# A change to a kernel

A Trainium2 kernel in raw Bass. Each change is traced through the code before it is run; then its result is given, and at the end why.

## The inputs

From the reference program:

~~~python
D_MODEL = 1024
BATCH = 1
SEQ = 256
DEPTH = 2
N_A = DEPTH // 2
N_B = DEPTH - N_A
H_A = 16
NOPE_A = 64
ROPE_A = 32
V_A = 64
Q_LORA = 768
KV_LORA = 256
WIDTH_A = H_A * V_A
QBLOCK = 128
H_B = 16
HD_B = 64
WIDTH_B = H_B * HD_B
MOBA_BLOCK = 256
MOBA_TOPK = 3
QCHUNK = 8
THETA = 10000.0
LN_EPS = 1e-5
RMS_EPS = 1e-6
ALPHA = (2 * DEPTH) ** 0.25
BETA = (8 * DEPTH) ** (-0.25)
DEPTH_2 = 1
EPS = 1e-6
GRID_W = 64
D_MIX = D_MODEL
GLA_HEADS = 4
GLA_DK = 64
GLA_DV = 128
GLA_KEY_WIDTH = GLA_HEADS * GLA_DK
GLA_WIDTH = GLA_HEADS * GLA_DV
GLA_GATE_RANK = 16
GLA_GATE_NORM = 16.0
GLA_CHUNK = 64
ATT_HEADS = 8
ATT_KV_HEADS = 2
ATT_HEAD_DIM = 64
ATT_WIDTH = ATT_HEADS * ATT_HEAD_DIM
ATT_KV_WIDTH = ATT_KV_HEADS * ATT_HEAD_DIM
Q_BLOCK = 128
ROPE_THETA = 10000.0
N_GROUPS = 8
EXPERTS_PER_GROUP = 8
N_EXPERTS = N_GROUPS * EXPERTS_PER_GROUP
TOP_K = 2
D_EXPERT = 512
MOE_BLOCK = 128
D_IN = 2336
_drawn_inputs = setup_inputs
def setup_inputs(seed=0):
    out = dict(first_inputs(seed))
    for name, value in second_inputs(seed + 1).items():
        if name != "x":
            out[name + "_2"] = value
    return out
def setup_inputs(seed=0):
    import zlib
    import numpy as np
    out = dict(_drawn_inputs(seed))
    spreads = {}
    factors = {'mla_q_norm': 8.0,
     'mla_kv_norm': 8.0,
     'gla_up_fwd_bias_2': 3.324,
     'gla_up_bwd_bias_2': 2.951,
     'gla_out_gain_2': 6.815,
     'q_norm_gain_2': 3.028,
     'k_norm_gain_2': 4.171,
     'att_out_gain_2': 3.177,
     'norm2_gain_2': 2.891,
     'b_group_2': 6.954,
     'b_expert_2': 8.0,
     'final_gain_2': 2.834}
    for name, (base, spread) in spreads.items():
        noise = np.random.default_rng([zlib.crc32(name.encode()), seed]).standard_normal(out[name].shape)
        drawn = base * np.exp(spread * noise) if base else spread * noise
        out[name] = __import__('jax').numpy.asarray(drawn.astype(out[name].dtype))
    for name, factor in factors.items():
        out[name] = (out[name] * factor).astype(out[name].dtype)
    return out
~~~

## The kernel

This version passes the check below. Parts that the changes do not touch are left out, as marked.

~~~python
from contextlib import ExitStack
import numpy as np
import concourse.bass as bass
from concourse import mybir
ALU = mybir.AluOpType
ACT = mybir.ActivationFunctionType
AX = mybir.AxisListType
F32 = mybir.dt.float32
F32R = mybir.dt.float32r
BF16 = mybir.dt.bfloat16
I32 = mybir.dt.int32
P = 128
D = 1024
SEQ = 256
TILES = SEQ // P
KD = D // P
# ... lines 17 to 31 left out
NG, EPG = 8, 8
NE = NG * EPG
FE = 512
SLOTS = 32
GROUP = 4
ROUNDS = NE // GROUP
PASSES = SEQ // SLOTS
BIG = 1e30
RING = 6
FRONT = 4
FRONT_SLOT = (4, 0, 2, 3)
SLOT = 4096
LAG = 2
BLOCKS = (
# ... lines 46 to 55 left out
JOBS = []
# ... lines 57 to 66 left out
JOB = {job: n for n, job in enumerate(JOBS)}
def block_of(job):
    name, b, _ = job
    first = min(i for i, x in enumerate(BLOCKS) if x[0] == name)
# ... lines 71 to 110 left out
    src, dst = i[:, None], i[None, :]
# ... lines 112 to 129 left out
    at, out = 0, {}
# ... lines 131 to 134 left out
def build(nc, t):
    where, const_cols = const_layout()
    with ExitStack() as ctx:
        def sb(name, shape, dt=F32):
            return ctx.enter_context(nc.sbuf_tensor(name, shape, dt))
        def sem(name):
            return ctx.enter_context(nc.semaphore(name))
        bank = [ctx.enter_context(nc.psum_tensor(f"bank{i}", [P, 512], F32)) for i in range(8)]
# ... lines 143 to 153 left out
        ring = sb("ring", [P, RING, SLOT])
        ring_lo = shared("ring_lo", [P, RING, SLOT], ring_at)
        consts = sb("consts", [P, const_cols])
        res = sb("res", [P, TILES, D])
# ... lines 158 to 162 left out
        spare = sb("spare", [P, 2, SLOT])
        def within_spare(name, shape, at, dt=F32):
# ... lines 165 to 179 left out
        early_down = nc.alloc_sbuf_tensor_at("early_down", [P, SLOT], F32, offset=val_at)
# ... lines 181 to 185 left out
        tmp = sb("tmp", [P, 2, 1024])
        small = sb("small", [P, 512])
# ... lines 188 to 194 left out
        router_b = sb("router_b", [P, NG + NE])
        pick_gain = sb("pick_gain", [P, KD])
        rank = sb("rank", [P, TILES, NE])
        gates = sb("gates", [P, TILES, NE])
        largest = sb("largest", [P, 1], I32)
        def const(name):
            a, n = where[name]
            return consts[:, a:a + n]
        ident = const("ident")
# ... lines 204 to 226 left out
        final_row = tmp[:, 1, :]
        extra = qk.rearrange("p (m n) -> p m n", m=2)
        picked = expert_area[:, 0:1024].rearrange("p (c s) -> p c s", c=KD)
        weighted = expert_area[:, 1280:1536].rearrange("p (t s) -> p t s", t=2)
        back = expert_area[:, 1536:1792]
        act_g = expert_area[:, 1792:1920]
        hidden = expert_area[:, 1920:2048]
        unused = consts[:, where["cum_fwd"][0]:where["iota"][0]]
        expert_out = unused[:, 0:1024]
        hidden_t = unused[:, 1024:1152]
# ... lines 237 to 239 left out
        top1, best1, top1_negative, top2, best2, ratio = (small[:, a:a + 2] for a in (168, 170, 172, 174, 176, 178))
        share, share1, share2 = (small[:, a:a + 2] for a in (180, 182, 184))
        logits = small[:, 0:2 * (NG + NE)].rearrange("p (t n) -> p t n", t=TILES)
        routing = tmp[:, 0, :].rearrange("p (t n) -> p t n", t=TILES)
# ... lines 244 to 255 stand in the diff
        ident_landed = sem("ident_landed")
        consts_landed = sem("consts_landed")
        gains_landed = sem("gains_landed")
        ln_landed = sem("ln_landed")
        row_landed = sem("row_landed")
# ... lines 261 to 267 left out
        proj_in_sbuf = sem("proj_in_sbuf")
# ... lines 269 to 308 left out
        routed_ready = sem("routed_ready")
        logits_in_psum = sem("logits_in_psum")
# ... lines 311 to 324 stand in the diff
        picked_in_psum = sem("picked_in_psum")
        picked_ready = sem("picked_ready")
        back_in_psum = sem("back_in_psum")
        back_ready = sem("back_ready")
        hidden_in_psum = sem("hidden_in_psum")
        silu_done = sem("silu_done")
        hidden_ready = sem("hidden_ready")
        hidden_t_in_psum = sem("hidden_t_in_psum")
        hidden_t_ready = sem("hidden_t_ready")
        down_in_psum = sem("down_in_psum")
        down_drained_act = sem("down_drained_act")
        down_drained_dve = sem("down_drained_dve")
        last_landed = [sem(f"last_landed{i}") for i in range(4)]
        last_weighted_ready = sem("last_weighted_ready")
        last_back_in_psum = sem("last_back_in_psum")
# ... lines 340 to 349 stand in the diff
        out_stored = sem("out_stored")
# ... lines 351 to 353 left out
        for name, n in (("x", 4), ("gains", 1), ("latents", 4), ("q_a", 8), ("k_a", 8), ("att_a", 32), ("o_a", 4),
                        ("x1", 4), ("k_b", 4), ("q_b", 4), ("att_b", 32), ("o_b", 4), ("u", 4),
# ... lines 356 to 361 stand in the diff
        OUT0 = {"a": 0, "b": 4, "g": 8}
# ... lines 363 to 401 left out
        def _(sp):
            sp.dma_start(consts[:, 0:P], t["consts"][:, 0:P]).then_inc(ident_landed, 16)
# ... lines 404 to 428 left out
            for b, (name, kc, first, n) in enumerate(BLOCKS):
# ... lines 430 to 435 left out
                dst = ring[:, slot_of(b), 0:kc * n].rearrange("p (c n) -> p c n", c=kc)
# ... lines 437 to 442 left out
            def gate_or_up(name, e, dst, signal):
                src = t[name][0, bass.ds(e, 1)].rearrange("e (p c) f -> p (e c f)", c=KD)
                sp.dma_start(dst, src).then_inc(signal, 16)
            def down(e, dst, signal):
                src = t["w_down_2"][0, bass.ds(e, 1)].rearrange("e (a p k) n -> p (e a) (k n)", a=2, k=2)
                sp.dma_start(dst.rearrange("p (a n) -> p a n", a=2), src).then_inc(signal, 16)
            def load_expert(e, parity, gate_up_free, down_free):
                gate_up_free()
                for k, name in enumerate(("w_gate_2", "w_up_2")):
                    gate_or_up(name, e, ring[:, 3 * parity + k, :], gate_up_landed[parity])
                down_free()
                down(e, ring[:, 5 - 3 * parity, :], down_landed[parity])
            def projected(name, b):
                sp.wait_ge(proj_in_psum, JOB[name, b, TILES - 1] + 1)
            def hidden_taken(count):
                return lambda: sp.wait_ge(hidden_in_psum, count)
            def down_taken(count):
                return lambda: sp.wait_ge(down_in_psum, count)
            def load_further_experts(first, rounds, before=0):
                with sp.Fori(0, rounds) as r:
                    for i in range(GROUP):
                        taken = before + first + GROUP * r + (GROUP - 1 + i)
                        load_expert(GROUP * r + (first + GROUP + i), i % 2, hidden_taken(taken), down_taken(taken))
            def load_last_expert():
                e = NE - 1
                gate_up = ring[:, 3:5, :].rearrange("p m (c f) -> p m c f", c=KD)
                hidden_taken(e - 1)()
                src = t["w_gate_2"][0, e].rearrange("(p c) f -> p c f", c=KD)
                sp.dma_start(gate_up[:, 0], src).then_inc(last_landed[0], 16)
                src = t["w_up_2"][0, e].rearrange("(p c) f -> p c f", c=KD)
                for half in range(2):
                    at = slice(4 * half, 4 * half + 4)
                    sp.dma_start(gate_up[:, 1, at], src[:, at]).then_inc(last_landed[half], 16)
                down_taken(e - 1)()
                src = t["w_down_2"][0, e].rearrange("(a p k) n -> a p (k n)", a=2, k=2)
                for half in range(2):
                    sp.dma_start(ring[:, 2, 2048 * half:2048 * half + 2048], src[half]).then_inc(
                        last_landed[2 + half], 16)
            def load_first_experts():
# ... lines 482 to 487 left out
                sp.wait_ge(decay_in_psum, 2)
                sp.wait_ge(gqa_ready, 2)
                gate_or_up("w_up_2", 3, spare[:, 1, :], first_gate_up_landed[3])
                sp.wait_ge(gla_summed, 2)
                down(2, early_down[:], first_down_landed[2])
                gate_or_up("w_up_2", 1, extra[:, 1, :], first_gate_up_landed[1])
                sp.wait_ge(scores_in_psum, UNIT0["g"] + UNITS_G)
                gate_or_up("w_gate_2", 1, extra[:, 0, :], first_gate_up_landed[1])
                sp.wait_ge(gla_gated, 2)
                sp.wait_ge(out_in_psum, OUT0["g"] + TILES)
                gate_or_up("w_gate_2", 3, spare[:, 0, :], first_gate_up_landed[3])
                projected("w_out_2", 0)
# ... lines 500 to 522 stand in the diff
            load_last_expert()
            sp.wait_ge(routing_ready, 1)
            most = sp.value_load(largest[0:1, 0:1], min_val=0, max_val=SEQ)
            with sp.If(most > SLOTS):
# ... lines 527 to 530 left out
            for n in range(4):
                tile, half = n // 2, slice(512 * (n % 2), 512 * (n % 2) + 512)
                sp.wait_ge(out_ready, n + 1)
                sp.dma_start(t["out"][0, tile * P:(tile + 1) * P, half], wide[:, tile, half]).then_inc(out_stored, 16)
            sp.wait_ge(out_stored, 16 * 4)
        @block.gpsimd
        def _(pool):
# ... lines 538 to 553 left out
            def zero_other_heads():
                pool.wait_ge(proj_in_psum, JOB["moba_w_in", 0, 1] + 1)
# ... lines 556 to 572 left out
        def _(act):
# ... lines 574 to 587 left out
            def load_row(dst, src, signal):
                act.dma_start(dst, src.rearrange("(a n) -> a n", a=1).to_broadcast([P, src.shape[0]])).then_inc(
                    signal, 16)
# ... lines 591 to 600 left out
            def link(ins):
                chain[0] += 1
                ins.then_inc(act_chain, 1)
                act.wait_ge(act_chain, chain[0])
# ... lines 605 to 763 left out
            act.wait_ge(proj_in_sbuf, JOB["moba_w_o", 1, 1] + 1)
# ... lines 765 to 772 left out
            for tile in range(TILES):
# ... lines 774 to 777 left out
                nc.scalar.activation(log, log, ACT.Ln, bias=const("ones")[:, 0:1]).then_inc(decay_log, 1)
            for tile in range(TILES):
# ... lines 780 to 782 left out
                nc.scalar.mul(gla_qk[:, tile, GW:512], src[:, GW:512], norm1(tile)).then_inc(proj_in_sbuf, 1)
            for tile in range(TILES):
# ... lines 785 to 797 left out
                nc.scalar.mul(val[:, tile, 0:512], src[:], norm1(tile)).then_inc(proj_in_sbuf, 1)
                if tile == 0:
                    split_hi(block_of(("w_in_2", 4, 0)), 0)
            for tile in range(TILES):
                src = start_job(("w_in_2", 4, tile))
                nc.scalar.activation(gate[:, tile, 0:512], src[:], ACT.Silu, scale=norm1(tile)).then_inc(
                    proj_in_sbuf, 1)
            nc.scalar.activation(small[:, 194:195], const("ones")[:, 0:1], ACT.Exp)
            for tile in range(TILES):
                act.wait_ge(gla_intra, tile + 1)
                nc.scalar.copy(wide[:, tile, 0:512], proj_bank[tile][:]).then_inc(gla_copied, 1)
# ... lines 809 to 815 stand in the diff
                n, a, _ = RSQRT[f"norm2t{tile}"]
                act.wait_ge(rsqrt_done, n + 1)
                nc.scalar.mul(routed[:, tile].rearrange("p c k -> p k c"),
                              res[:, tile, :].rearrange("p (k c) -> p k c", c=KD), rstd[:, a:a + 1]).then_inc(
                    routed_ready, 1)
            for tile in range(TILES):
                act.wait_ge(tops_ready, tile + 1)
                nc.scalar.activation(g_exp[:, tile, :], logits[:, tile, 0:NG], ACT.Exp,
                                     bias=g_negative[:, tile:tile + 1], accum_out=g_sum[:, tile:tile + 1])
                nc.scalar.activation(ratio[:, tile:tile + 1], top2[:, tile:tile + 1], ACT.Exp,
# ... lines 826 to 837 stand in the diff
                        silu_gate(base + r, i)
                        drain_down(base + r, i)
# ... lines 840 to 855 stand in the diff
                                            accum_out=small[:, 144 + half:145 + half])
            last.then_inc(final_squared, 1)
        @block.vector
        def _(dve):
            chain = [0]
            def link(ins):
                chain[0] += 1
                ins.then_inc(dve_chain, 1)
                dve.wait_ge(dve_chain, chain[0])
# ... lines 865 to 874 left out
            def drain(dst, gain=None, rows=P, width=512):
# ... lines 876 to 948 left out
            for k in range(2):
# ... lines 950 to 952 left out
                for tile in range(TILES):
# ... lines 954 to 956 left out
                    for x in range(2):
                        dst = rope_g[:, 2 * k + 1, at].rearrange("p (d two) -> p d two", two=2)[:, :, x]
# ... lines 959 to 1229 left out
            for n, (way, step) in enumerate(KV_ORDER):
                chunk = step if way == 0 else NCHUNK - 1 - step
                src = sum_bank[n % 4][:].rearrange("p (a e) -> p a e", a=2)
                dst = state_of(way, step)
# ... lines 1234 to 1244 left out
            for tile in range(TILES):
                for way in range(2):
                    mask = const("cum_fwd" if way == 0 else "cum_bwd")[:, P:2 * P].bitcast(I32)
                    for odd in range(2):
# ... lines 1249 to 1251 left out
                        dst = masked[:, way, :].rearrange("p (a o s) -> p a o s", a=2, o=2)[:, :, odd, :]
# ... lines 1253 to 1280 left out
            def add_output(tile, half):
                n = JOB["w_out_2", half, tile]
                at = slice(512 * half, 512 * half + 512)
                dve.wait_ge(proj_in_psum, n + 1)
                nc.vector.tensor_tensor(res[:, tile, at], res[:, tile, at], proj_bank[n % 2][:], ALU.add).then_inc(
# ... lines 1286 to 1292 left out
            def descending(n):
                return const("desc")[:, NE - n:NE]
            def choose(tile):
                at = slice(tile, tile + 1)
# ... lines 1297 to 1304 stand in the diff
                link(nc.vector.tensor_reduce(g_best[:, at], g_work[:, tile, :], AX.X, ALU.max))
                link(nc.vector.tensor_scalar(g_low[:, tile, :], g_work[:, tile, :], g_best[:, at], BIG, ALU.is_equal,
# ... lines 1307 to 1320 left out
                nc.vector.scalar_tensor_tensor(chosen[:, tile, :], work2[:, tile, :], best2[:, at], hot1[:, tile, :],
                                               ALU.is_equal, ALU.add).then_inc(mask_ready, 1)
                nc.vector.tensor_scalar(g_negative[:, at], g_top[:, at], -1.0, None, ALU.mult)
                nc.vector.tensor_scalar(top1_negative[:, at], top1[:, at], -1.0, None, ALU.mult).then_inc(tops_ready, 1)
# ... lines 1325 to 1331 stand in the diff
                    const("iota").rearrange("p (e s) -> p e s", e=1).to_broadcast([P, GROUP, SLOTS]),
                    rank[:, tile, bass.ds(GROUP * r, GROUP)].rearrange("p (e s) -> p e s", s=1).to_broadcast(
                        [P, GROUP, SLOTS]), ALU.is_equal).then_inc(onehot_ready, 1)
# ... lines 1335 to 1353 left out
            def weights(r, n):
                dve.wait_ge(onehot_ready, 3 * n + 2)
# ... lines 1356 to 1361 left out
                last.then_inc(onehot_ready, 1)
            def take_picked(n):
                for half in range(2):
                    dve.wait_ge(picked_in_psum, 2 * n + (half + 1))
                    gains = pick_gain[:, 4 * half:4 * half + 4].rearrange("p (c a) -> p c a", a=1)
                    nc.vector.tensor_tensor(picked[:, 4 * half:4 * half + 4, :],
                                            bank[half][:].rearrange("p (c s) -> p c s", c=4),
# ... lines 1369 to 1386 stand in the diff
                    dve.wait_ge(onehot_ready, 3 * n + 3)
                    onehots(r + 1)
                take_back(n)
# ... lines 1390 to 1400 stand in the diff
                for tile in range(TILES):
                    last = nc.vector.tensor_copy(
                        last_weighted[:, tile, :].rearrange("p (j s) -> p j s", j=4),
# ... lines 1404 to 1407 left out
                for i in range(GROUP):
# ... lines 1409 to 1421 stand in the diff
            link(nc.vector.reciprocal(share1, share))
# ... lines 1423 to 1427 left out
            link(last)
# ... lines 1429 to 1456 stand in the diff
            for half in range(2):
                last = nc.vector.bn_stats(stats[:, half, :], final_sum[1][half][:])
# ... lines 1459 to 1474 left out
        def _(pe):
# ... lines 1476 to 1488 left out
            def project(job, between=()):
                n = JOB[job]
                name, part, tile = job
# ... lines 1492 to 1502 left out
                first = 6 if name == "mla_w_ukv" else 0
# ... lines 1504 to 1509 left out
            def project_piece(job, piece, chunks=range(4)):
# ... lines 1511 to 1514 left out
                dst = proj_bank[n % 2][:, 0:BLOCKS[b][3]]
# ... lines 1516 to 1535 left out
            def attention(kind, units, depth, scores, values, beside):
                def score(u):
                    h, tile = unit_of(kind, u)
                    keys = keys_of(kind, tile)
                    dst = score_bank_of(kind, u)
# ... lines 1541 to 1773 left out
            for tile in range(TILES):
# ... lines 1775 to 1793 left out
                pe.wait_ge(proj_in_sbuf, JOB["w_in_2", 4, tile] + 1)
# ... lines 1795 to 1816 left out
            def stream_transposed(tile, half):
                pe.wait_ge(proj_in_sbuf, JOB["w_out_2", half, tile] + 1)
# ... lines 1819 to 1832 left out
            project(("w_out_2", 0, 1), {2: lambda: (stream_transposed(0, 0), stream_transposed(0, 1)),
# ... lines 1834 to 1842 stand in the diff
                for c in range(KD):
                    last = nc.tensor.matmul(bank[c // 4][:, P * (c % 4):P * (c % 4) + P], routed[:, tile, c, :],
                                            onehot[:, tile, :], start=(tile == 0 and c % 4 == 0), stop=(tile == TILES - 1),
                                            skip_group_check=True)
                    if c % 4 == 3 and tile == TILES - 1:
                        last.then_inc(picked_in_psum, 1)
# ... lines 1849 to 1862 stand in the diff
                pe.wait_ge(onehot_ready, 3 * n + 2)
                for c in range(KD):
                    for tile in range(TILES):
                        last = nc.tensor.matmul(bank[c // 4][:, P * (c % 4):P * (c % 4) + P],
# ... lines 1867 to 1869 left out
                        last.then_inc(picked_in_psum, 1)
# ... lines 1871 to 1955 stand in the diff
                rows = slice(0, SLOTS * (GROUP - 1))
# ... lines 1957 to 1964 stand in the diff
                for half in range(2):
                    pe.wait_ge(last_landed[half], 16 * (2 - half))
                    gate_and_up(i, ring[:, 3:5, :], range(4 * half, 4 * half + 4))
# ... lines 1968 to 1971 left out
                pe.wait_ge(last_back_ready, 1)
                down_drained(x + 1)
                for turn in range(2):
                    for tile, j in ((0, turn), (0, 2 + turn), (1, 1 - turn), (1, 3 - turn)):
                        rows = slice(SLOTS * j, SLOTS * j + SLOTS)
                        last = nc.tensor.matmul(final_sum[tile][j // 2][:, 256 * (j % 2):256 * (j % 2) + 256],
                                                last_back[rows, P * tile:P * tile + P], last_out[rows, :],
                                                start=False, stop=(turn == 1), skip_group_check=True)
                        if turn and j >= 2:
                            last.then_inc(final_in_psum, 1)
# ... lines 1982 to 2005 stand in the diff
    nc = bacc.Bacc("TRN2", target_bir_lowering=False, num_devices=1,
# ... lines 2007 to 2014 left out
~~~

## The check

Each version is built for the chip and then run in the instruction-level simulator with its race detector on. The run must end, and the outputs must be finite and agree with the reference within bounds. A version can fail by a data race, a semaphore race, a deadlock, NaN or inf, wrong values, a read of memory that it has not written, or a refusal by the build. The simulator fills memory that was never written with NaN and refuses most reads of bytes that still belong to an earlier tile.

## Change 1, to the kernel above

~~~diff
--- before.py
+++ after.py
@@ -244,12 +244,17 @@
         g_work, g_low = routing[:, :, 0:NG], routing[:, :, NG:2 * NG]
         work1, hot1, second, work2, chosen, part2 = (routing[:, :, a:a + NE] for a in (16, 80, 144, 208, 272, 336))
         q_scale = small[:, 192:194]
-        logit_bank, rank_bank = bank[4:6], bank[6:8]
+        logit_bank = bank[6:8]
+        ranks_in = [bank[6][:, P:P + NE], bank[2][:, 0:NE]]
+        counts_in = bank[3][:, 0:NE]
         routed = wide.rearrange("p t (c k) -> p t c k", c=KD)
         last_weighted = tmp[:, 0, 0:2 * P].rearrange("p (t s) -> p t s", t=TILES)
         last_back = tmp[:, 0, 2 * P:4 * P]
         last_out = onehot.rearrange("p t s -> p (t s)")
-        final_sum = [[bank[0], bank[1]], [bank[5], bank[6]]]
+        final_sum = [[bank[4], bank[5]], [bank[6], bank[7]]]
+        hidden_in, hidden_t_in = bank[2][:, 0:2 * P], bank[2][:, 2 * P:3 * P]
+        back_in, down_in = bank[3][:, 0:2 * P], bank[3][:, 2 * P:4 * P]
+        late_down = [tmp[:, 1, :], res[:, 0, :], tmp[:, 0, :], res[:, 1, :]]
         x_landed = [sem(f"x_landed{i}") for i in range(2)]
         x_hi_drained = sem("x_hi_drained")
         quarter_landed = [sem(f"quarter_landed{i}") for i in range(3)]
@@ -311,14 +316,16 @@
         mask_ready = sem("mask_ready")
         tops_ready = sem("tops_ready")
         gates_exp = sem("gates_exp")
+        logits_taken = sem("logits_taken")
         rank_moved = sem("rank_moved")
         ranks_in_psum = sem("ranks_in_psum")
         total_in_psum = sem("total_in_psum")
         routing_ready = sem("routing_ready")
         first_gate_up_landed = [sem(f"first_gate_up_landed{i}") for i in range(GROUP)]
         first_down_landed = [sem(f"first_down_landed{i}") for i in range(GROUP)]
-        first_half_used = sem("first_half_used")
-        restart_landed = sem("restart_landed")
+        first_part_used = sem("first_part_used")
+        second_gate_up_landed = [sem(f"second_gate_up_landed{i}") for i in range(GROUP)]
+        second_down_landed = [sem(f"second_down_landed{i}") for i in range(GROUP)]
         gate_up_landed = [sem(f"gate_up_landed{i}") for i in range(2)]
         down_landed = [sem(f"down_landed{i}") for i in range(2)]
         onehot_ready = sem("onehot_ready")
@@ -340,10 +347,10 @@
         last_back_ready = sem("last_back_ready")
         final_begun = sem("final_begun")
         final_in_psum = sem("final_in_psum")
-        final_kept = sem("final_kept")
         final_squared = sem("final_squared")
         sum_in_psum = sem("sum_in_psum")
-        sum_added = sem("sum_added")
+        res_kept = sem("res_kept")
+        gates_ready = sem("gates_ready")
         act_chain = sem("act_chain")
         dve_chain = sem("dve_chain")
         out_ready = sem("out_ready")
@@ -356,6 +363,7 @@
                         ("z", 2), ("gla", 2), ("gqa_q", 2), ("gqa_k", 2), ("att_g", 16), ("mixed", 4), ("routed", 4)):
             TR[name] = count
             count += n
+        ALL_SUMS = 4 * (ROUNDS * PASSES - 1)
         UNITS_A = UNITS_B = H * TILES
         UNITS_G = QH * TILES
         UNIT0 = {"a": 0, "b": UNITS_A, "g": UNITS_A + UNITS_B}
@@ -500,23 +508,45 @@
                 gate_or_up("w_gate_2", 2, ring[:, 3, :], first_gate_up_landed[2])
                 projected("w_out_2", 1)
                 gate_or_up("w_up_2", 2, ring[:, 4, :], first_gate_up_landed[2])
+                src = t["w_down_2"][0, 3].rearrange("(a p k) n -> a k p n", a=2, k=2)
+                for n in range(4):
+                    if n % 2:
+                        sp.wait_ge(res_kept, n + 1)
+                        sp.wait_ge(routed_ready, n // 2 + 1)
+                    if n == 2:
+                        sp.wait_ge(gates_ready, 1)
+                    sp.dma_start(late_down[n], src[n // 2, n % 2]).then_inc(first_down_landed[3], 16)
             load_first_experts()
-            sp.wait_ge(first_half_used, 1)
-            for half in range(2):
-                if half:
+            for part in range(4):
+                if part < 3:
+                    sp.wait_ge(first_part_used, part + 1)
+                else:
                     hidden_taken(1)()
-                at = slice(2048 * half, 2048 * half + 2048)
+                at = slice(1024 * part, 1024 * part + 1024)
                 for k, name in enumerate(("w_gate_2", "w_up_2")):
                     sp.dma_start(ring[:, k, at], t[name][0, 4].rearrange("(p c) f -> p (c f)", c=KD)[:, at]).then_inc(
-                        gate_up_landed[0] if half else restart_landed, 16)
+                        second_gate_up_landed[0], 16)
             down_taken(1)()
-            down(3, ring[:, 2, :], first_down_landed[3])
+            down(5, ring[:, 2, :], second_down_landed[1])
+            hidden_taken(2)()
+            for k, name in enumerate(("w_gate_2", "w_up_2")):
+                gate_or_up(name, 6, extra[:, k, :], second_gate_up_landed[2])
             down_taken(2)()
-            down(4, ring[:, 5, :], down_landed[0])
-            load_expert(5, 1, hidden_taken(3), down_taken(4))
-            for e in (6, 7):
+            down(4, ring[:, 5, :], second_down_landed[0])
+            hidden_taken(3)()
+            for k, name in enumerate(("w_gate_2", "w_up_2")):
+                gate_or_up(name, 5, ring[:, 3 + k, :], second_gate_up_landed[1])
+            down_taken(3)()
+            down(6, early_down[:], second_down_landed[2])
+            hidden_taken(4)()
+            for k, name in enumerate(("w_gate_2", "w_up_2")):
+                gate_or_up(name, 7, spare[:, k, :], second_gate_up_landed[3])
+            down_taken(6)()
+            down(7, ring[:, 2, :], second_down_landed[3])
+            load_expert(8, 0, hidden_taken(5), down_taken(5))
+            for e in range(9, 3 * GROUP):
                 load_expert(e, e % 2, hidden_taken(e - 1), down_taken(e - 1))
-            load_further_experts(GROUP, ROUNDS - 3)
+            load_further_experts(2 * GROUP, ROUNDS - 4)
             for i in range(GROUP - 1):
                 e = NE - GROUP + i
                 load_expert(e, i % 2, hidden_taken(e - 1), down_taken(e - 1))
@@ -809,7 +839,6 @@
             softmax_units("g", UNITS_G)
             head_squares(UNITS_G)
             act.wait_ge(gla_gated, 2)
-            load_row(final_row, t["final_gain_2"], row_landed)
             for tile in range(TILES):
                 act.wait_ge(proj_in_sbuf, JOB["w_out_2", 1, tile] + 1)
                 squares(res[:, tile, :], 186 + tile, unused).then_inc(sumsq_done, 1)
@@ -826,12 +855,12 @@
                                      bias=top1_negative[:, tile:tile + 1]).then_inc(gates_exp, 1)
             def silu_gate(n, i):
                 act.wait_ge(hidden_in_psum, GROUP * n + (i + 1))
-                nc.scalar.activation(act_g, bank[2][:, 0:P], ACT.Silu).then_inc(silu_done, 1)
+                nc.scalar.activation(act_g, hidden_in[:, 0:P], ACT.Silu).then_inc(silu_done, 1)
             def drain_down(n, i):
                 act.wait_ge(down_in_psum, GROUP * n + (i + 1))
-                nc.scalar.copy(expert_out[SLOTS * i:SLOTS * i + SLOTS, 0:256], bank[4][0:32, 0:256])
+                nc.scalar.copy(expert_out[SLOTS * i:SLOTS * i + SLOTS, 0:256], down_in[0:32, :])
                 nc.scalar.copy(expert_out[SLOTS * i:SLOTS * i + SLOTS, 256:512],
-                               bank[4][32:64, 0:256]).then_inc(down_drained_act, 1)
+                               down_in[32:64, :]).then_inc(down_drained_act, 1)
             def expert_rounds(rounds, base):
                 with act.Fori(0, rounds) as r:
                     for i in range(GROUP):
@@ -840,16 +869,17 @@
             act.wait_ge(routing_ready, 1)
             most = act.value_load(largest[0:1, 0:1], min_val=0, max_val=SEQ)
             expert_rounds(ROUNDS - 1, 0)
+            load_row(final_row, t["final_gain_2"], row_landed)
             for i in range(GROUP - 1):
                 silu_gate(ROUNDS - 1, i)
                 drain_down(ROUNDS - 1, i)
             silu_gate(ROUNDS - 1, GROUP - 1)
             act.wait_ge(down_in_psum, NE)
-            nc.scalar.copy(last_out[0:64, :], bank[4][0:64, 0:256]).then_inc(down_drained_act, 1)
+            nc.scalar.copy(last_out[0:64, :], down_in[0:64, :]).then_inc(down_drained_act, 1)
             with act.If(most > SLOTS):
                 with act.Fori(1, PASSES) as p:
                     expert_rounds(ROUNDS, ROUNDS * p)
-                act.wait_ge(final_in_psum, TILES + 1)
+                act.wait_ge(sum_in_psum, ALL_SUMS)
             act.wait_ge(final_in_psum, 1)
             for half in range(2):
                 last = nc.scalar.activation(expert_area[:, 512 * half:512 * half + 512], final_sum[0][half][:], ACT.Square,
@@ -1297,8 +1327,9 @@
                 g, e = logits[:, tile, 0:NG], logits[:, tile, NG:]
                 r = rsqrt(f"norm2t{tile}")
                 dve.wait_ge(logits_in_psum, tile + 1)
-                link(nc.vector.scalar_tensor_tensor(logits[:, tile, :], logit_bank[tile][:, 0:NG + NE], r, router_b[:],
-                                                    ALU.mult, ALU.add))
+                nc.vector.scalar_tensor_tensor(logits[:, tile, :], logit_bank[tile][:, 0:NG + NE], r, router_b[:],
+                                               ALU.mult, ALU.add).then_inc(logits_taken, 1)
+                dve.wait_ge(logits_taken, tile + 1)
                 link(nc.vector.tensor_reduce(g_top[:, at], g, AX.X, ALU.max))
                 link(nc.vector.scalar_tensor_tensor(g_work[:, tile, :], g, g_top[:, at], descending(NG), ALU.is_equal,
                                                     ALU.mult))
@@ -1325,7 +1356,7 @@
             def ranked(tile):
                 dve.wait_ge(ranks_in_psum, tile + 1)
                 dve.wait_ge(mask_ready, tile + 1)
-                link(nc.vector.tensor_tensor(rank[:, tile, :], rank_bank[tile][:, 0:NE], chosen[:, tile, :], ALU.mult))
+                link(nc.vector.tensor_tensor(rank[:, tile, :], ranks_in[tile], chosen[:, tile, :], ALU.mult))
             def onehot_of(r, tile):
                 nc.vector.tensor_tensor(
                     onehot[:, tile, :].rearrange("p (e s) -> p e s", e=GROUP),
@@ -1369,18 +1400,18 @@
                                             gains.to_broadcast([P, 4, P]), ALU.mult).then_inc(picked_ready, 1)
             def take_back(n):
                 dve.wait_ge(back_in_psum, n + 1)
-                nc.vector.tensor_copy(back, bank[3][:, 0:256]).then_inc(back_ready, 1)
+                nc.vector.tensor_copy(back, back_in).then_inc(back_ready, 1)
             def hidden_of(x):
                 dve.wait_ge(silu_done, x + 1)
-                nc.vector.tensor_tensor(hidden, act_g, bank[2][:, P:2 * P], ALU.mult).then_inc(hidden_ready, 1)
+                nc.vector.tensor_tensor(hidden, act_g, hidden_in[:, P:2 * P], ALU.mult).then_inc(hidden_ready, 1)
                 dve.wait_ge(hidden_t_in_psum, x + 1)
-                nc.vector.tensor_copy(hidden_t, bank[3][:, 256:384]).then_inc(hidden_t_ready, 1)
+                nc.vector.tensor_copy(hidden_t, hidden_t_in).then_inc(hidden_t_ready, 1)
             def drain_down(n, i):
                 dve.wait_ge(down_in_psum, GROUP * n + i + 1)
-                nc.vector.tensor_copy(expert_out[SLOTS * i:SLOTS * i + SLOTS, 512:768], bank[4][64:96, 0:256])
+                nc.vector.tensor_copy(expert_out[SLOTS * i:SLOTS * i + SLOTS, 512:768], down_in[64:96, :])
                 nc.vector.tensor_copy(expert_out[SLOTS * i:SLOTS * i + SLOTS, 768:1024],
-                                      bank[4][96:128, 0:256]).then_inc(down_drained_dve, 1)
-            def expert_round(r, n, skipped=0, following=True):
+                                      down_in[96:128, :]).then_inc(down_drained_dve, 1)
+            def expert_round(r, n, following=True):
                 weights(r, n)
                 take_picked(n)
                 if following:
@@ -1390,11 +1421,6 @@
                 for i in range(GROUP):
                     hidden_of(GROUP * n + i)
                     drain_down(n, i)
-                for k in range(4):
-                    tile, half = k // 2, k % 2
-                    dve.wait_ge(sum_in_psum, 4 * n + (k + 1 - skipped))
-                    dst = res[:, tile, 512 * half:512 * half + 512]
-                    nc.vector.tensor_tensor(dst, dst, bank[5 + k % 3][:], ALU.add).then_inc(sum_added, 1)
             def last_round(n):
                 weights(n, n)
                 dve.wait_ge(onehot_ready, 3 * n + 3)
@@ -1409,13 +1435,13 @@
                     hidden_of(GROUP * n + i)
                     if i == 0:
                         dve.wait_ge(last_back_in_psum, 1)
-                        nc.vector.tensor_copy(last_back, bank[7][:, 0:256]).then_inc(last_back_ready, 1)
+                        nc.vector.tensor_copy(last_back, bank[0][:, 0:256]).then_inc(last_back_ready, 1)
                     if i < GROUP - 1:
                         drain_down(n, i)
                 dve.wait_ge(down_in_psum, GROUP * n + GROUP)
-                nc.vector.tensor_copy(last_out[64:P, :], bank[4][64:P, 0:256]).then_inc(down_drained_dve, 1)
+                nc.vector.tensor_copy(last_out[64:P, :], down_in[64:P, :]).then_inc(down_drained_dve, 1)
             dve.wait_ge(total_in_psum, 1)
-            link(nc.vector.tensor_reduce(small[:, 190:191], logit_bank[1][:, P:P + NE], AX.X, ALU.max))
+            link(nc.vector.tensor_reduce(small[:, 190:191], counts_in, AX.X, ALU.max))
             nc.vector.tensor_copy(largest[:], small[:, 190:191]).then_inc(routing_ready, 1)
             dve.wait_ge(gates_exp, 2)
             link(nc.vector.scalar_tensor_tensor(share, ratio, 1.0, g_sum, ALU.add, ALU.mult))
@@ -1429,28 +1455,24 @@
             for tile in range(TILES):
                 last = nc.vector.scalar_tensor_tensor(gates[:, tile, :], hot1[:, tile, :], share1[:, tile:tile + 1],
                                                       part2[:, tile, :], ALU.mult, ALU.add)
-            link(last)
+            last.then_inc(gates_ready, 1)
+            dve.wait_ge(gates_ready, 1)
             with dve.Fori(0, ROUNDS - 1) as r:
                 expert_round(r, r)
             dve.wait_ge(routing_ready, 1)
             most = dve.value_load(largest[0:1, 0:1], min_val=0, max_val=SEQ)
             last_round(ROUNDS - 1)
             with dve.If(most > SLOTS):
-                for tile in range(TILES):
-                    dve.wait_ge(final_in_psum, tile + 1)
-                    for half in range(2):
-                        nc.vector.tensor_copy(res[:, tile, 512 * half:512 * half + 512],
-                                              final_sum[tile][half][:]).then_inc(final_kept, 1)
-                dve.wait_ge(final_kept, 4)
+                dve.wait_ge(final_in_psum, TILES)
                 with dve.Fori(1, PASSES) as p:
                     dve.wait_ge(onehot_ready, 3 * ROUNDS * p)
                     nc.vector.tensor_scalar(rank[:], rank[:], -float(SLOTS), None, ALU.add).then_inc(rank_moved, 1)
                     dve.wait_ge(rank_moved, p)
                     onehots(0)
                     with dve.Fori(0, ROUNDS - 1) as r:
-                        expert_round(r, ROUNDS * p + r, 4)
-                    expert_round(ROUNDS - 1, ROUNDS * p + (ROUNDS - 1), 4, False)
-                dve.wait_ge(final_in_psum, 2 * TILES)
+                        expert_round(r, ROUNDS * p + r)
+                    expert_round(ROUNDS - 1, ROUNDS * p + (ROUNDS - 1), False)
+                dve.wait_ge(sum_in_psum, ALL_SUMS)
             stats = small[:, 128:140].rearrange("p (c s) -> p c s", c=2)
             dve.wait_ge(row_landed, 16)
             dve.wait_ge(final_in_psum, 2)
@@ -1834,9 +1856,13 @@
                                         6: lambda: router(0, range(KD))})
             def rank_first():
                 pe.wait_ge(mask_ready, 1)
-                nc.tensor.matmul(rank_bank[0][:, 0:NE], const("tri"), chosen[:, 0, :], start=True, stop=True).then_inc(
+                nc.tensor.matmul(ranks_in[0], const("tri"), chosen[:, 0, :], start=True, stop=True).then_inc(
                     ranks_in_psum, 1)
-                nc.tensor.matmul(rank_bank[1][:, 0:NE], const("ones"), chosen[:, 0, :], start=True, stop=False)
+            def keep_residual(tile, half):
+                if half == 0:
+                    pe.wait_ge(proj_in_sbuf, JOB["w_out_2", 1, tile] + 1)
+                nc.tensor.matmul(final_sum[tile][half][:], ident, res[:, tile, 512 * half:512 * half + 512],
+                                 start=True, stop=False, skip_group_check=True).then_inc(res_kept, 1)
             def pick_first(tile):
                 pe.wait_ge(onehot_ready, tile + 1)
                 pe.wait_ge(routed_ready, tile + 1)
@@ -1849,14 +1875,21 @@
             project(("w_out_2", 1, 1), {6: lambda: stream_transposed(1, 0), 7: rank_first})
             router(1, range(4))
             stream_transposed(1, 1)
+            keep_residual(0, 0)
             router(1, range(4, KD))
             pe.wait_ge(proj_in_sbuf, JOB["w_out_2", 1, 1] + 1)
             pick_first(0)
+            nc.tensor.matmul(ranks_in[1], const("ones"), chosen[:, 0, :], start=True, stop=False, skip_group_check=True)
+            keep_residual(0, 1)
+            pe.wait_ge(onehot_ready, 1)
+            keep_residual(1, 0)
+            pe.wait_ge(logits_taken, 2)
+            keep_residual(1, 1)
             pe.wait_ge(mask_ready, 2)
-            nc.tensor.matmul(rank_bank[1][:, 0:NE], const("tri"), chosen[:, 1, :], start=False, stop=True).then_inc(
-                ranks_in_psum, 1)
-            for tile in range(TILES):
-                last = nc.tensor.matmul(logit_bank[1][:, P:P + NE], const("ones"), chosen[:, tile, :], start=(tile == 0),
+            nc.tensor.matmul(ranks_in[1], const("tri"), chosen[:, 1, :], start=False, stop=True,
+                             skip_group_check=True).then_inc(ranks_in_psum, 1)
+            for tile in range(TILES):
+                last = nc.tensor.matmul(counts_in, const("ones"), chosen[:, tile, :], start=(tile == 0),
                                         stop=(tile == 1))
             last.then_inc(total_in_psum, 1)
             def pick_tokens(n):
@@ -1871,85 +1904,96 @@
             def turn_weights(n):
                 pe.wait_ge(onehot_ready, 3 * n + 3)
                 for tile in range(TILES):
-                    last = nc.tensor.transpose(bank[3][:, P * tile:P * tile + P], weighted[:, tile, :], ident)
+                    last = nc.tensor.transpose(back_in[:, P * tile:P * tile + P], weighted[:, tile, :], ident)
                 last.then_inc(back_in_psum, 1)
-            def gate_and_up(i, gate_up, chunks, restart=False):
+            def gate_and_up(i, gate_up, chunks, released=False):
                 both = gate_up.rearrange("p m (c a q k) -> p m c a k q", c=KD, a=2, k=2)
                 for c in chunks:
                     for j in range(4):
-                        last = nc.tensor.matmul(bank[2][SLOTS * j:SLOTS * j + SLOTS, 0:256],
+                        last = nc.tensor.matmul(hidden_in[SLOTS * j:SLOTS * j + SLOTS, :],
                                                 picked[:, c, SLOTS * i:SLOTS * i + SLOTS],
                                                 both[:, :, c, j // 2, j % 2, :], start=(c == 0),
                                                 stop=(c == KD - 1))
-                if c == KD - 1:
-                    last.then_inc(hidden_in_psum, 1)
-                elif restart:
-                    last.then_inc(first_half_used, 1)
+                    if c == KD - 1:
+                        last.then_inc(hidden_in_psum, 1)
+                    elif released and c % 2:
+                        last.then_inc(first_part_used, 1)
             def transpose_hidden(x):
                 pe.wait_ge(hidden_ready, x + 1)
-                nc.tensor.transpose(bank[3][:, 256:384], hidden, ident).then_inc(hidden_t_in_psum, 1)
+                nc.tensor.transpose(hidden_t_in, hidden, ident).then_inc(hidden_t_in_psum, 1)
                 pe.wait_ge(hidden_t_ready, x + 1)
             def down(down_w, chunks):
-                w = down_w.rearrange("p (k d) -> p k d", k=4)
+                w = down_w if isinstance(down_w, list) else [down_w[:, D * k:D * k + D] for k in range(4)]
                 for k in chunks:
                     for j in range(4):
-                        last = nc.tensor.matmul(bank[4][SLOTS * j:SLOTS * j + SLOTS, 0:256],
+                        last = nc.tensor.matmul(down_in[SLOTS * j:SLOTS * j + SLOTS, :],
                                                 hidden_t[:, SLOTS * k:SLOTS * k + SLOTS],
-                                                w[:, k, 256 * j:256 * j + 256], start=(k == 0), stop=(k == 3))
+                                                w[k][:, 256 * j:256 * j + 256], start=(k == 0), stop=(k == 3))
                 if k == 3:
                     last.then_inc(down_in_psum, 1)
             def down_drained(x):
                 pe.wait_ge(down_drained_act, x)
                 pe.wait_ge(down_drained_dve, x)
-            def expert(n, i, first=False, unsignalled=0):
+            def gate_up_of(n, i):
+                if n == 0:
+                    return (ring[:, 0:2, :], extra, ring[:, 3:5, :], spare)[i]
+                if n == 1 and i >= 2:
+                    return (extra, spare)[i - 2]
+                return ring[:, 3 * (i % 2):3 * (i % 2) + 2, :]
+            def down_of(n, i):
+                if n == 0:
+                    return (ring[:, 2, :], ring[:, 5, :], early_down, late_down)[i]
+                if n == 1 and i == 2:
+                    return early_down
+                return ring[:, 5 - 3 * (i % 2), :]
+            def expert(n, i, fixed=None, unsignalled=0):
                 x = GROUP * n + i
-                gate_up, down_w = ring[:, 3 * (i % 2):3 * (i % 2) + 2, :], ring[:, 5 - 3 * (i % 2), :]
-                if first:
-                    gate_up = (ring[:, 0:2, :], extra, ring[:, 3:5, :], spare)[i]
-                    down_w = (ring[:, 2, :], ring[:, 5, :], early_down, ring[:, 2, :])[i]
-                if first:
+                gate_up, down_w = gate_up_of(fixed, i), down_of(fixed, i)
+                if fixed == 0:
                     pe.wait_ge(first_gate_up_landed[i], 32)
+                elif fixed == 1:
+                    pe.wait_ge(second_gate_up_landed[i], 32 if i else 128)
                 else:
-                    pe.wait_ge(gate_up_landed[i % 2], 64 * (n - 1) + (32 * (i // 2) + 32 - 32 * unsignalled * (i % 2)))
+                    pe.wait_ge(gate_up_landed[i % 2], 64 * (n - 2) + (32 * (i // 2) + 32 - 32 * unsignalled * (i % 2)))
                 if i == 0:
                     for half in range(2):
                         pe.wait_ge(picked_ready, 2 * n + half + 1)
-                        gate_and_up(i, gate_up, range(4 * half, 4 * half + 4), first and half == 0)
+                        gate_and_up(i, gate_up, range(4 * half, 4 * half + 4), fixed == 0)
                     turn_weights(n)
                 else:
                     gate_and_up(i, gate_up, range(KD))
                 transpose_hidden(x)
-                if first:
-                    pe.wait_ge(first_down_landed[i], 16)
+                if fixed == 0:
+                    pe.wait_ge(first_down_landed[i], 64 if i == 3 else 16)
+                elif fixed == 1:
+                    pe.wait_ge(second_down_landed[i], 16)
                 else:
-                    pe.wait_ge(down_landed[i % 2], 32 * (n - 1) + (16 * (i // 2) + 16 - 16 * unsignalled * (i % 2)))
+                    pe.wait_ge(down_landed[i % 2], 32 * (n - 2) + (16 * (i // 2) + 16 - 16 * unsignalled * (i % 2)))
                 if i:
                     down_drained(x)
                 down(down_w, range(4))
-            def expert_round(n, first=False, unsignalled=0):
-                if first:
+            def expert_round(n, fixed=None, unsignalled=0):
+                if fixed == 0:
                     pick_first(1)
                 else:
                     pick_tokens(n)
                 for i in range(GROUP):
-                    expert(n, i, first, unsignalled)
+                    expert(n, i, fixed, unsignalled)
                 pe.wait_ge(back_ready, n + 1)
                 down_drained(GROUP * n + GROUP)
                 for k in range(4):
                     tile, half = k // 2, k % 2
-                    if k == 3:
-                        pe.wait_ge(sum_added, 4 * n + (1 - 4 * unsignalled))
-                    nc.tensor.matmul(bank[5 + k % 3][:], back[:, P * tile:P * tile + P],
-                                     expert_out[:, 512 * half:512 * half + 512], start=True,
-                                     stop=True).then_inc(sum_in_psum, 1)
+                    nc.tensor.matmul(final_sum[tile][half][:], back[:, P * tile:P * tile + P],
+                                     expert_out[:, 512 * half:512 * half + 512], start=False, stop=False,
+                                     skip_group_check=True).then_inc(sum_in_psum, 1)
             def last_round(n):
                 pick_tokens(n)
+                expert(n, 0)
                 pe.wait_ge(last_weighted_ready, 1)
-                pe.wait_ge(sum_added, 4 * n)
                 for tile in range(TILES):
-                    last = nc.tensor.transpose(bank[7][:, P * tile:P * tile + P], last_weighted[:, tile, :], ident)
+                    last = nc.tensor.transpose(bank[0][:, P * tile:P * tile + P], last_weighted[:, tile, :], ident)
                 last.then_inc(last_back_in_psum, 1)
-                for i in range(GROUP - 1):
+                for i in range(1, GROUP - 1):
                     expert(n, i)
                 pe.wait_ge(back_ready, n + 1)
                 down_drained(GROUP * n + GROUP - 1)
@@ -1957,8 +2001,6 @@
                 for tile in range(TILES):
                     for half in range(2):
                         at = slice(512 * half, 512 * half + 512)
-                        nc.tensor.matmul(final_sum[tile][half][:], ident, res[:, tile, at], start=True, stop=False,
-                                         skip_group_check=True)
                         nc.tensor.matmul(final_sum[tile][half][:], back[rows, P * tile:P * tile + P],
                                          expert_out[rows, at], start=False, stop=False, skip_group_check=True)
                 i, x = GROUP - 1, GROUP * n + GROUP - 1
@@ -1982,24 +2024,17 @@
                     if turn == 0:
                         last.then_inc(final_begun, 1)
                         pe.wait_ge(final_begun, 1)
-            expert_round(0, first=True)
-            pe.wait_ge(restart_landed, 32)
+            for n in range(2):
+                expert_round(n, fixed=n)
             pe.wait_ge(routing_ready, 1)
             most = pe.value_load(largest[0:1, 0:1], min_val=0, max_val=SEQ)
-            with pe.Fori(1, ROUNDS - 1) as r:
+            with pe.Fori(2, ROUNDS - 1) as r:
                 expert_round(r)
             last_round(ROUNDS - 1)
             with pe.If(most > SLOTS):
-                pe.wait_ge(final_kept, 4)
                 with pe.Fori(1, PASSES) as p:
                     with pe.Fori(0, ROUNDS) as r:
                         expert_round(ROUNDS * p + r, unsignalled=1)
-                pe.wait_ge(sum_added, 4 * (ROUNDS * PASSES - 1))
-                for tile in range(TILES):
-                    for half in range(2):
-                        last = nc.tensor.matmul(final_sum[tile][half][:], ident, res[:, tile, 512 * half:512 * half + 512],
-                                                start=True, stop=True)
-                    last.then_inc(final_in_psum, 1)
 def kernel(**inputs):
     import concourse.bacc as bacc
     from concourse.bass_utils import run_bass_kernel_spmd as run
~~~

### Trace

Step 1. Hunks in order.
- Names: `logit_bank` moves to banks 6-7, `ranks_in` to bank 6 cols 128:192 and bank 2 cols 0:64, `counts_in` to bank 3. `final_sum` becomes banks 4-7. `hidden_in` and `hidden_t_in` share bank 2, `back_in` and `down_in` share bank 3. `late_down` spans `tmp` and `res`.
- Semaphores: `logits_taken`, `first_part_used`, `second_*`, `res_kept` and `gates_ready` are new; `first_half_used`, `restart_landed`, `final_kept` and `sum_added` go. `ALL_SUMS` = 4*(16*8-1) = 508.
- SP: expert 3's down weights load early in four pieces; experts 4 to 7 get fixed buffers; `load_further_experts(2 * GROUP, ROUNDS - 4)`.
- ACT: `load_row` moves later; operands are renamed; the If waits `sum_in_psum`.
- DVE: additions into `res` disappear, `gates_ready` appears, waits change.
- PE: `keep_residual`, the split rank matmuls, `gate_up_of`, `down_of`, accumulating sums, and bank 0 for the last transposes.

Step 2. Does `keep_residual` overwrite something live? (0,0) and (0,1) write banks 4 and 5. (1,0) writes bank 6, which held tile 0's logits and rank. It follows `pe.wait_ge(onehot_ready, 1)`, and DVE issues that one-hot after `ranked(0)` read bank 6 and after `choose(0)`. (1,1) writes bank 7 after `pe.wait_ge(logits_taken, 2)`. `rank_first` starts a group in bank 6 while logits lie there, but start clears bits, not data, and `mask_ready` 1 follows the logits read. Live data is safe here. Earlier users of banks 6 and 7 before `router(0, ...)` are in left-out lines.

Step 3. Do the rank partials survive? `ranks_in[1]` starts bank 2 with `ones`, then the next bank 2 matmul is `tri` with `start=False`; between them come banks 5, 6 and 7 only. Its bits remain set, so it accumulates. `counts_in` is in bank 3, so DVE reading bank 2 beside it is a different bank. Earlier transposes through banks 2 or 3, if any, must have drained for `router(1, range(4, KD))` to read its operands; the drain lines are left out.

Step 4. Is bank 2 safe in the rounds? `gate_and_up` for expert 0 waits `picked_ready`, which DVE signals after `ranked(1)`. ACT reads `hidden_in[:, 0:P]`, then DVE after `silu_done`, then PE transposes after `hidden_ready`; the next matmuls follow `hidden_t_ready`. No two engines overlap. The transpose clears bits of a finished group.

Step 5. Could PE's `down` hit bank 3 while DVE's `take_back` reads it? For i=0 there is no `down_drained`. However `transpose_hidden` waits `hidden_ready` and `hidden_t_ready`, both issued by DVE after `take_back(n)`, and the Trainium skill describes the VectorE queue as strict FIFO. For i>0, `down_drained(x)` covers ACT and DVE. The next `turn_weights` follows `down_drained(GROUP * n + GROUP)`. At round 0, `counts_in` is read before `onehot_ready` 3.

Step 6. Does the accumulation across rounds keep its bits? Each residual matmul uses `start=True` over all 512 columns and 128 partitions. The skill's PSUM page says a start clears the whole 2 KiB bank; later starts are in banks 0, 1, 2 and 3 only. Sums use `start=False` in banks 4-7, in round 0, in round 7, in the last round and in the extra passes. Residual plus every expert contribution is formed once; the old restart with `ident` is gone together with DVE's additions. Nobody reads banks 4-7 until the end.

Step 7. Late down pieces. `src[a, k]` is [128, 1024]; n = 2a+k matches the slot order of `p (k d)`. n=0 writes `tmp[:, 1, :]`; `final_row` is now loaded only after ACT's 15 rounds, past expert 3's use. n=1 overwrites `res[:, 0, :]` after `res_kept` 2 and `routed_ready` 1: ACT's squares precede its routed multiply, PE's `stream_transposed` precedes the keeps. n=2 overwrites `tmp[:, 0, :]`, where `hot1`, `part2` and `chosen` live, after `gates_ready`; PE's `chosen` reads ended before `total_in_psum`, which DVE awaited. n=3 waits `res_kept` 4 and `routed_ready` 2. Four DMAs give 64, the value PE awaits. Older users of `tmp[:, 1, :]` are left out, though SP has passed `gla_gated` and both `w_out_2` projections.

Step 8. Can SP's waits there deadlock? `gates_ready` needs `routing_ready`, `gates_exp` and PE's counts, none depending on these loads. PE's expert 3 needs them only afterwards. DVE's one-hot for tile 1 likewise. No cycle.

Step 9. Part release. Inside `for c`, `released` gives increments at c = 1, 3, 5; c=7 gives `hidden_in_psum`. SP waits 1, 2, 3, then hidden 1. Each part is 1024 columns, two chunks of 512. Eight DMAs make 128, matching `32 if i else 128`.

Step 10. Buffers for experts 4-7. Down 5 to ring 2 after down 1; gate/up 6 to `extra` after hidden 2; down 4 to ring 5 after down 2; gate/up 5 to ring 3:5 after hidden 3; down 6 to `early_down` after down 3; gate/up 7 to `spare` after hidden 4; down 7 to ring 2 after down 6, expert 5 being its last reader. `down_of(1, ...)` gives ring 5, ring 2, `early_down`, ring 2; `gate_up_of` agrees. Of these loads, expert 4 needs only down 4, issued after down 2, so no cycle. Down 7's wait on 6 precedes expert 8's loads, merely late.

Step 11. Steady loads. Expert 8 waits 5 and 5, ring 0:2 and 5 last used by expert 4. Expert 9 waits 8, so ring 2 is past expert 7. `load_further_experts`: r=0, i=0 gives e=12, taken 11; r=11, i=3 gives 59; then 60-62 and 63. PE at n=2 waits 32, 32, 64, 64. At n=16, i=0 waits 64*14+32 = 928: 28 earlier loads plus one. i=1 waits 896: 27 plus one. The down counts are half of that, consistent.

Step 12. Last round. PE does `expert(n, 0)` then transposes into bank 0, whose picks were read before `picked_ready` 2n+2. DVE waits `last_back_in_psum` after `hidden_of` of expert 0, while PE needs no further DVE signal to reach the transpose except `last_weighted_ready`; that increment sits in left-out lines, but the DVE copy is issued before the expert loop. `last_weighted` in `tmp[:, 0, :]` comes long after expert 3. No deadlock.

Step 13. Extra passes. DVE rewrites `onehot`, aliased by `last_out`, after `final_in_psum` 2. Rounds outside the first last round number 127, times 4 is 508 increments, equal to `ALL_SUMS`. ACT and DVE both wait for it before reading banks 4-7. `expert_out` is rewritten only after a later `down_in_psum`, and matmuls complete in order.

Step 14. Weighing. No fault was followed to the end. The riskiest new access is the DMA over `res` and `tmp` while routing is live; `sp.wait_ge(res_kept, n + 1)`, the `routed_ready` wait and `sp.wait_ge(gates_ready, 1)` close it. What remains is the earlier use of banks 4-7 in left-out lines. The forecast is a pass.

Verdict before the run: it passes the check (chance of passing: 80 in 100).

### Result

The version passed the check. It also gave the right result on a Trainium2 chip.

## Why change 1 passed

A near version failed with a data race:

~~~text
RaceCondition: Single-core race (core 0)
WRITE(res) without proper synchronization with prior op READ(res) which is PE instruction #1910, but this WRITE is only synchronized with PE instructions through #1909. The current op is SDMA packets on HWDGE queue of SP (qSPDynamicHW) engines 0,1,2,3,4,5,6,7,8,9,10,11,12,13,14,15 (#64 on engine 0).
Prior Instruction I-5288 :  PE Matmult wait:S[proj_in_sbuf]>=64 out=[dt.float32@bank6_set:[[512, 128], [1, 512]]] in=[dt.float32@res_set+1024:[[2048, 128], [1, 512]], dt.float32@consts_set:[[2016, 128], [1, 128]]] start_tensor_calc=True stop_tensor_calc=False tile_size=(128, 128) tile_position=(0, 0)  update:S[res_kept]++1
[cut]
~~~

From that version to this one (the hunks that bear on the fault; 4 others are left out):

~~~diff
--- before.py
+++ after.py
@@ -255,5 +255,5 @@
         hidden_in, hidden_t_in = bank[2][:, 0:2 * P], bank[2][:, 2 * P:3 * P]
         back_in, down_in = bank[3][:, 0:2 * P], bank[3][:, 2 * P:4 * P]
-        late_down = [tmp[:, 1, :], res[:, 1, :], tmp[:, 0, :], res[:, 0, :]]
+        late_down = [tmp[:, 1, :], res[:, 0, :], tmp[:, 0, :], res[:, 1, :]]
         x_landed = [sem(f"x_landed{i}") for i in range(2)]
         x_hi_drained = sem("x_hi_drained")
@@ -510,10 +511,9 @@
                 src = t["w_down_2"][0, 3].rearrange("(a p k) n -> a k p n", a=2, k=2)
                 for n in range(4):
-                    if n == 1:
-                        sp.wait_ge(res_kept, 2)
+                    if n % 2:
+                        sp.wait_ge(res_kept, n + 1)
+                        sp.wait_ge(routed_ready, n // 2 + 1)
                     if n == 2:
                         sp.wait_ge(gates_ready, 1)
-                    if n == 3:
-                        sp.wait_ge(res_kept, 4)
                     sp.dma_start(late_down[n], src[n // 2, n % 2]).then_inc(first_down_landed[3], 16)
             load_first_experts()
~~~

The easiest break is the early load of expert 3's down weights over `res`. The SP queue overwrites a tile of `res` while PE still has `keep_residual` matmuls reading it. PE issues them as (0,0), (0,1), (1,0), (1,1), each adding one to `res_kept`. A count of 2 therefore releases `res[:, 0, :]` only, and `res[:, 1, :]` needs 4.

The near version put `res[:, 1, :]` second in `late_down` and guarded it with `sp.wait_ge(res_kept, 2)`. The message names the unprotected reader: a matmul into bank 6 (`bank6_set`), reading `res_set+1024` and updating `res_kept`. With 1024 columns per tile, that is `keep_residual(1, 0)`, the third increment. The write was ordered with PE only through #1909, one instruction short of #1910.

Here the list reads `res[:, 0, :]` second and `res[:, 1, :]` fourth. `sp.wait_ge(res_kept, n + 1)` asks for 2 at n = 1 and 4 at n = 3, so each write follows both reads of its own tile. `sp.wait_ge(routed_ready, n // 2 + 1)` adds ACT's last read of that tile, the `routed` multiply.

The deciding rule comes from the code and the message: an overwrite must be ordered after every earlier reader of the bytes written, and here the `res_kept` wait gives that order for PE only if it reaches the increment of the tile's last `keep_residual`. The simulator and a chip run both gave the right result for this version; the near version on a chip is not run.

The trace in hindsight. The forecast was right. Step 7 decided it: it paired n=1 with `res_kept` 2 on `res[:, 0, :]` and n=3 with `res_kept` 4 on tile 1, which is exactly what the near version got wrong. Recounted: 4*(16*8-1) = 508 = 4*127; 64*14+32 = 928 = 29 loads of 32; 896 = 28 of 32; eight DMAs give 128. Steps 2, 3, 7, 12 and 14 rested in part on left-out lines: earlier users of banks 2, 3 and 4-7, of `tmp[:, 1, :]`, and the `last_weighted_ready` increment. The pass settles those doubts for the runs made.

To carry over. When a DMA reuses a buffer whose readers count up one semaphore, list the readers in issue order and check that each wait value reaches the last reader of that very slice, especially where the order of the slices changes.
